# A change to a kernel

A Trainium2 kernel in raw Bass. Each change is traced through the code before it is run; then its result is given, and at the end why.

## The inputs

From the reference program:

~~~python
D_MODEL = 1024
BATCH = 1
SEQ = 256
DEPTH = 2
CHUNK = 64
N_A = DEPTH // 2
N_B = DEPTH - N_A
RET_HEADS = 4
RET_DK = D_MODEL // RET_HEADS
RET_DV = 2 * RET_DK
RET_V = RET_HEADS * RET_DV
MLA_HEADS = 8
QK_NOPE = 128
QK_ROPE = 64
V_HEAD = 128
Q_LORA = 256
KV_LORA = 128
Q_BLOCK = 128
N_EXPERTS = 16
N_GROUPS = 4
EXPERTS_PER_GROUP = N_EXPERTS // N_GROUPS
TOP_K = 2
D_EXPERT = 512
ROPE_THETA = 10000.0
EPS = 1e-6
kernel_name = "yoco_retention_mla_grouped_moe"
_drawn_inputs = setup_inputs
def setup_inputs(seed: int = 0) -> dict:
    key = jax.random.key(seed)
    ks = jax.random.split(key, 32)
    f32 = jnp.float32
    D = D_MODEL
    def nrm(k, shape, fan_in, mult=1.0):
        return jax.random.normal(k, shape, f32) * (mult * fan_in ** -0.5)
    def gain(k, shape):
        return 1.0 + 0.02 * jax.random.normal(k, shape, f32)
    offset = jax.random.randint(ks[2], (BATCH, 1), 0, 4096, dtype=jnp.int32)
    positions = offset + jnp.arange(SEQ, dtype=jnp.int32)[None, :]
    return {
        "x": jax.random.normal(ks[0], (BATCH, SEQ, D), f32),
        "c": jax.random.normal(ks[1], (BATCH, D), f32),
        "positions": positions,
        "w_mod": nrm(ks[3], (DEPTH, D, 6 * D), D, 0.5),
        "b_mod": 0.02 * jax.random.normal(ks[4], (DEPTH, 6 * D), f32),
        "norm_mix": gain(ks[5], (DEPTH, D)),
        "norm_ffn": gain(ks[6], (DEPTH, D)),
        "ret_w_in": nrm(ks[7], (N_A, D, 2 * D + 2 * RET_V), D),
        "ret_w_out": nrm(ks[8], (N_A, RET_V, D), RET_V),
        "w_mod_kv": nrm(ks[9], (D, 2 * D), D, 0.5),
        "b_mod_kv": 0.02 * jax.random.normal(ks[10], (2 * D,), f32),
        "norm_kv": gain(ks[11], (D,)),
        "mla_w_kv_a": nrm(ks[12], (D, KV_LORA + QK_ROPE), D),
        "mla_kv_norm": gain(ks[13], (KV_LORA,)),
        "mla_w_kv_b": nrm(ks[14], (KV_LORA, MLA_HEADS * (QK_NOPE + V_HEAD)), KV_LORA),
        "mla_w_q_a": nrm(ks[15], (N_B, D, Q_LORA), D),
        "mla_q_norm": gain(ks[16], (N_B, Q_LORA)),
        "mla_w_q_b": nrm(ks[17], (N_B, Q_LORA, MLA_HEADS * (QK_NOPE + QK_ROPE)), Q_LORA),
        "mla_w_o": nrm(ks[18], (N_B, MLA_HEADS * V_HEAD, D), MLA_HEADS * V_HEAD),
        "router_w": nrm(ks[19], (D, N_EXPERTS), D),
        "router_b": 0.01 * jax.random.normal(ks[20], (N_EXPERTS,), f32),
        "moe_w_gate": nrm(ks[21], (DEPTH, N_EXPERTS, D, D_EXPERT), D),
        "moe_w_up": nrm(ks[22], (DEPTH, N_EXPERTS, D, D_EXPERT), D),
        "moe_w_down": nrm(ks[23], (DEPTH, N_EXPERTS, D_EXPERT, D), D_EXPERT),
        "final_norm": gain(ks[24], (D,)),
    }
def setup_inputs(seed=0):
    import zlib
    import numpy as np
    out = dict(_drawn_inputs(seed))
    spreads = {}
    factors = {'b_mod_kv': 4.69,
     'norm_kv': 8.0,
     'mla_kv_norm': 8.0,
     'mla_q_norm': 8.0,
     'final_norm': 2.86}
    for name, (base, spread) in spreads.items():
        noise = np.random.default_rng([zlib.crc32(name.encode()), seed]).standard_normal(out[name].shape)
        drawn = base * np.exp(spread * noise) if base else spread * noise
        out[name] = __import__('jax').numpy.asarray(drawn.astype(out[name].dtype))
    for name, factor in factors.items():
        out[name] = (out[name] * factor).astype(out[name].dtype)
    return out
~~~

## The kernel

This version passes the check below. Parts that the changes do not touch are left out, as marked.

~~~python
from contextlib import ExitStack
import numpy as np
import concourse.bass as bass
from concourse import mybir
F32 = mybir.dt.float32
I32 = mybir.dt.int32
ALU = mybir.AluOpType
ACT = mybir.ActivationFunctionType
AX = mybir.AxisListType
P = 128
D = 1024
KT = D // P
SEQ = 256
# ... lines 14 to 19 left out
NE, NG, EG = 16, 4, 4
DE = 512
PAIRS = NE // 2
# ... lines 23 to 26 left out
RING = 6
# ... lines 28 to 103 left out
MOE_AT = [N_RET, N_RET + 6 * PAIRS - OUTSIDE + 6]
MLA_AT = N_RET + 6 * PAIRS - OUTSIDE
# ... lines 106 to 108 left out
def build_kernel(nc, t, out):
    with ExitStack() as ctx:
# ... lines 111 to 159 left out
        row_id = sb("row_id", [P, 1], I32)
        place_two = sb("place_two", [P, TT, 2])
        place = sb("place", [P, TT, NE])
        most = sb("most", [P, 2, PAIRS])
# ... lines 164 to 190 left out
        on, sg = acc[:, :, 0:512], acc[:, :, 512:1024]
# ... lines 192 to 201 left out
        hid = take(DE)
        hidT = take(DE).rearrange("p (k s) -> p k s", s=P)
        yg = take(D)
        parts = sil[:, 0:SEQ]
        pick = take(256).rearrange("p (t s) -> p t s", t=TT)
        pick_last = take(256).rearrange("p (t s) -> p t s", t=TT)
        pickT = take(256).rearrange("p (t s) -> p t s", t=TT)
        assert at[0] <= spare
        at[0] = kept
        hnT = take(2048).rearrange("p (k s) -> p k s", s=SEQ)
        oT = hnT
        small = take(14)
        smax = small[:, 0:6].rearrange("p (b n) -> p b n", b=3)
        ssum = small[:, 6:10].rearrange("p (b n) -> p b n", b=2)
        srec = small[:, 10:14].rearrange("p (b n) -> p b n", b=2)
        knT = take(2048).rearrange("p (k s) -> p k s", s=SEQ)
        vm = take(2048).rearrange("p (t n) -> p t n", t=TT)
        qnT = take(2048).rearrange("p (k s) -> p k s", s=SEQ)
        ckT = take(256)
        qaT = take(512).rearrange("p (k s) -> p k s", s=SEQ)
        krT = xnT[:].rearrange("p k s -> p (k s)").rearrange("p (g f s) -> p g f s", g=4, f=2)
        qrT = take(1024).rearrange("p (f g s) -> p f g s", f=2, g=2)
        mprod = acc[:].rearrange("p t d -> p (t d)").rearrange("p (i s) -> p i s", i=4)
        cn = take(256).rearrange("p (t n) -> p t n", t=TT)
        qn = xnT[:, 0:2, :]
        prob, probT = y[:, :, 0:384], y[:, :, 384:768]
        bank = [ctx.enter_context(nc.psum_tensor(f"bank{i}", [P, 512], F32)) for i in range(8)]
        mla_bank = bank[4:] + bank[:4]
        att_bank = [mla_bank[7], mla_bank[0], mla_bank[5]]
        ident = cst[:, C_IDENT:C_IDENT + P]
        tri = cst[:, C_TRI:C_TRI + P]
        ones = cst[:, C_ONES:C_ONES + P]
        slots0 = cst[:, C_SLOT:C_SLOT + SLOTS]
        outs = [nc.dram_tensor(f"outs{l}", (2 * SEQ, D), F32, kind="Internal").ap() for l in range(2)]
        def tok(tt):
            return slice(tt * P, (tt + 1) * P)
        def slot(i):
            return ring[:, i % RING, :]
        kr_w = slot(MLA_AT)[:, 2048:4096].rearrange("p (f k n) -> p f k n", f=2, k=KT)
        qr_w = slot(MLA_AT + 3)[:, 3072:4096].rearrange("p (f k n) -> p f k n", f=2, k=2)
        landed = [[sem(f"landed{f}_{i}") for i in range(RING)] for f in range(2)]
        spare_in = [sem(f"spare_in{i}") for i in range(2)]
        wo_used = sem("wo_used")
        gains_in, gains_turned, gcol_copied = (sem(n) for n in ("gains_in", "gains_turned", "gcol_copied"))
        x_in = [sem(f"x_in{i}") for i in range(TT)]
        small_in, pos_in, cst_in, decay_in, gb_in, fn_in, router_in = (
            sem(n) for n in ("small_in", "pos_in", "cst_in", "decay_in", "gb_in", "fn_in", "router_in"))
        raw_dve, raw_act = sem("raw_dve"), sem("raw_act")
        rows_turned, cols_copied, c_silu = (sem(n) for n in ("rows_turned", "cols_copied", "c_silu"))
        angles_ready, trig_ready = sem("angles_ready"), sem("trig_ready")
        dstep = sem("dstep")
        squares, meansq, roots, y_ready = (sem(n) for n in ("squares", "meansq", "roots", "y_ready"))
        y_turned, xn_dve, xn_act = sem("y_turned"), sem("xn_dve"), sem("xn_act")
        scales_ready, rows_copied, vecs_turned, vecs_ready = (
            sem(n) for n in ("scales_ready", "rows_copied", "vecs_turned", "vecs_ready"))
        mod_step, mod_sum, mod_folded, mod_stored = (
            sem(n) for n in ("mod_step", "mod_sum", "mod_folded", "mod_stored"))
        win_done, rope_mult, rope_done, v_copied, g_silu = (
            sem(n) for n in ("win_done", "rope_mult", "rope_done", "v_copied", "g_silu"))
        ret_scores, inner_ready, o_done, o_var, o_root, o_norm, yh_ready, yh_turned, yT_copied = (
            sem(n) for n in ("ret_scores", "inner_ready", "o_done", "o_var", "o_root", "o_norm",
                             "yh_ready", "yh_turned", "yT_copied"))
        mix_done, h_prod, h_ready = sem("mix_done"), sem("h_prod"), sem("h_ready")
        h_turned, ht_act, ht_dve, prep_ready, fixed_done, fixed_copied = (
            sem(n) for n in ("h_turned", "ht_act", "ht_dve", "prep_ready", "fixed_done", "fixed_copied"))
        rstd_ready, rt_sq, rt_root, logit_ready, counted = (
            sem(n) for n in ("rstd_ready", "rt_sq", "rt_root", "logit_ready", "counted"))
        logits, sig_ready, chosen_ready, ranked, bounds_ready = (
            sem(n) for n in ("logits", "sig_ready", "chosen_ready", "ranked", "bounds_ready"))
        stored = sem("stored")
        cpad_cleared, mod_parts = sem("cpad_cleared"), sem("mod_parts")
        wr_cleared, logit_parts, parts_copied = sem("wr_cleared"), sem("logit_parts"), sem("parts_copied")
        rope_w = sem("rope_w")
        ck_raw, kr_raw, qa_raw, lat_sq, lat_ms, lat_root, lat_norm, lat_turned, ckT_ready, qaT_ready = (
            sem(n) for n in ("ck_raw", "kr_raw", "qa_raw", "lat_sq", "lat_ms", "lat_root", "lat_norm",
                             "lat_turned", "ckT_ready", "qaT_ready"))
        kv_done, kv_act, kv_dve, qb_done, qb_act, qb_dve, kr_mult, kr_ready, qr_mult, qr_ready = (
            sem(n) for n in ("kv_done", "kv_act", "kv_dve", "qb_done", "qb_act", "qb_dve", "kr_mult",
                             "kr_ready", "qr_mult", "qr_ready"))
        att_masked, att_top = sem("att_masked"), sem("att_top")
# ... lines 282 to 288 stand in the diff
        placed, table_ready, picked_last, cleared, back_in, back_ready, held, row_none, zeroed = (
            sem(n) for n in ("placed", "table_ready", "picked_last", "cleared", "back_in", "back_ready", "held", "row_none", "zeroed"))
        class Count:
            def __init__(self, s):
                self.s, self.n = s, 0
            def step(self, eng, ins):
                self.n += 1
                ins.then_inc(self.s, 1)
                eng.wait_ge(self.s, self.n)
        block = ctx.enter_context(nc.Block())
        @block.sync
        def _(sp):
            def source(kind, n):
                if kind == "mod":
                    m, b = MODV[n // 2]
                    w = t["w_mod_kv"] if m == 2 else t["w_mod"][m]
                    if n < FIRST_MOD:
                        c = (1 - n % 2) * D + (n // 2) * 512
                        return w[:, c:c + 512].rearrange("(p k) n -> p k n", p=P)
                    return w[:, b * D:(b + 1) * D].rearrange("(p k) n -> p k n", p=P)[:, 4 * (n % 2):4 * (n % 2) + 4, :]
                if kind == "win":
                    b = WIN[n]
                    return t["ret_w_in"][0, :, b * 512:(b + 1) * 512].rearrange("(k p) n -> p k n", p=P)
                if kind == "wout":
                    return t["ret_w_out"][0, n * 512:(n + 1) * 512, :].rearrange("(p k) n -> p k n", p=P)
                if kind == "kva":
                    return t["mla_w_kv_a"].rearrange("(p k) n -> p k n", p=P)
                if kind == "qa":
                    return t["mla_w_q_a"][0].rearrange("(p k) n -> p k n", p=P)
                if kind == "kvb":
                    return t["mla_w_kv_b"].rearrange("(k p) n -> p k n", p=P)
                if kind == "qb":
                    return t["mla_w_q_b"][0].rearrange("(k p) n -> p k n", p=P)
                n = int(kind[2])
                return t["mla_w_o"][0, n * 512:(n + 1) * 512, :].rearrange("(k p) n -> p k n", p=P)
            def load(i, src, halves=(0, 1)):
                if len(src.shape) == 4:
                    dst = slot(i).rearrange("p (a k n) -> p a k n", a=2, k=2)
                    for f in halves:
                        sp.dma_start(dst[:, f], src[:, f]).then_inc(landed[f][i % RING], 16)
                    return
                k, n = src.shape[1], src.shape[2]
                dst = slot(i)[:, 0:k * n].rearrange("p (k n) -> p k n", k=k)
                for f in halves:
                    ks, ns = slice(0, k), slice(f * n // 2, (f + 1) * n // 2)
                    if k > 1:
                        ks, ns = slice(f * k // 2, (f + 1) * k // 2), slice(0, n)
                    sp.dma_start(dst[:, ks, ns], src[:, ks, ns]).then_inc(landed[f][i % RING], 16)
            def matrix(l, pair, j):
                w = t[("moe_w_gate", "moe_w_up", "moe_w_down")[j // 2]][l]
                w = w[bass.ds(pair * 2 + j % 2, 1)]
                if j < 4:
                    return w.rearrange("e (p k) n -> p (e k) n", p=P)
                return w.rearrange("e (a p k) n -> p (e a) k n", p=P, a=2)
            def released(i):
                kind, n = STREAM[i] if i < N_RET else (MLA_ITEMS[i - MLA_AT], 0)
                s, v = {"mod": (mod_sum, n + 1), "win": (win_done, 2 * n + 2), "wout": (wo_used, n + 1),
                        "kva": (kr_raw, 1), "qa": (qa_raw, 1), "kvb": (kv_done, 8), "qb": (qb_done, 6),
                        "wo0": (wo_used, 4), "wo1": (mix_done, 8)}[kind]
                if (kind, n) == ("wout", 3):
                    s, v = mix_done, 4
                sp.wait_ge(s, v)
            sp.dma_start(rows[0:1, :], t["c"]).then_inc(small_in, 16)
            sp.dma_start(rows[1:13, :], t["b_mod"].rearrange("l (r c) -> (l r) c", c=D)).then_inc(small_in, 16)
            for tt in range(TT):
                sp.dma_start(h[:, tt, :], t["x"][0, tok(tt), :]).then_inc(x_in[tt], 16)
            def first(kind, n, halves=(0, 1)):
                load(AT[(kind, n)], source(kind, n), halves)
            first("mod", 0)
            first("mod", 1)
            first("win", 0, (0,))
            first("win", 1, (0,))
            first("mod", 2)
            released(0)
            first("mod", 3)
            first("win", 2, (0,))
            for r in range(EARLY):
                first("win", r, (1,))
            for i in range(AT[("win", EARLY)], N_RET):
                kind, n = STREAM[i]
                released(i - RING)
                load(i, source(kind, n))
            for l in range(2):
# ... lines 372 to 388 left out
                def reload(i, pair, begun):
                    for f in range(2):
                        sp.wait_ge((S["gate_half"], S["gate_done"])[f], begun)
                        for j in range(2):
                            load(i + j, matrix(l, pair, j), (f,))
                    for j in range(2, 4):
                        freed(j, begun)
                        load(i + j, matrix(l, pair, j))
                    freed(4, begun)
                    for f in range(2):
                        for j in range(4, 6):
                            load(i + j, matrix(l, pair, j), (f,))
                def freed(j, begun):
                    if j == 0:
                        sp.wait_ge(S["gate_done"], begun)
                    if j == 2:
                        sp.wait_ge(S["up_done"], begun * 2)
                    if j == 4:
                        sp.wait_ge(S["down_done"], begun * 2)
                begun = sp.value_load(bounds[l][0:1, 1:2], min_val=1, max_val=ROUNDS * PAIRS * (l + 1))
                for f in range(2):
                    sp.wait_ge((S["gate_half"], S["gate_done"])[f], begun)
                    for j in (2, 3):
                        load(base + 4 + j, matrix(l, 1, j), (f,))
                sp.wait_ge(S["up_done"], begun * 2)
# ... lines 414 to 420 left out
                begun = sp.value_load(bounds[l][0:1, 2:3], min_val=1, max_val=ROUNDS * PAIRS * (l + 1))
                for f in range(2):
                    sp.wait_ge((S["gate_half"], S["gate_done"])[f], begun)
                    for j in (2, 3):
                        load(base + 8 + j, matrix(l, 2, j), (f,))
                sp.wait_ge(S["up_done"], begun * 2)
# ... lines 427 to 433 left out
                begun = sp.value_load(bounds[l][0:1, 3:4], min_val=1, max_val=ROUNDS * PAIRS * (l + 1))
# ... lines 435 to 441 left out
                with sp.Fori(4, PAIRS) as pair:
                    begun = sp.value_load(bounds[l][0:1, bass.ds(pair, 1)], min_val=1, max_val=ROUNDS * PAIRS * (l + 1))
                    reload(base + 14, pair, begun)
                if l == 0:
                    total = sp.value_load(bounds[l][0:1, PAIRS:PAIRS + 1], min_val=PAIRS, max_val=ROUNDS * PAIRS * (l + 1))
# ... lines 447 to 454 left out
        def _(pe):
            def arrived(i, extra=None, halves=(0, 1)):
                v = 16 * (i // RING + 1)
                for f in halves:
                    pe.wait_ge(landed[f][i % RING], v if extra is None else extra * 16 + v)
# ... lines 460 to 572 left out
            for r in range(EARLY, 12):
# ... lines 574 to 577 left out
                pair = (bank[0], bank[1]) if r % 2 == 0 else (bank[2], bank[3])
# ... lines 579 to 584 left out
                if r < 4:
                    for b in range(2):
                        for f in range(2):
                            c = (2 * b + f) * P
                            for k in range(KT):
                                ins = pe.matmul(pair[b][:, f * SEQ:(f + 1) * SEQ], w[:, k, c:c + P], xnT[:, k, :],
                                                start=(k == 0), stop=(k == KT - 1))
                        ins.then_inc(win_done, 1)
                else:
                    for tt in range(TT):
                        for k in range(KT):
                            ins = pe.matmul(pair[tt][:], xnT[:, k, tok(tt)], w[:, k, :],
# ... lines 597 to 666 left out
            def experts(l):
# ... lines 668 to 715 left out
                if l == 0:
                    pe.sem_inc(S["info_done"], 1)
                def rounds(pair, begin, end, here, w, last=False):
                    chosen_slots = pick_last if last else pick
                    with pe.Fori(begin, end) as u:
                        pe.wait_ge(S["picked"], u + pair + (PAIRS - 1) * l + (0 if last else 1))
                        for k in range(KT):
# ... lines 723 to 728 left out
                            if k % 4 == 3:
                                ins.then_inc(S["gathered"], 1)
# ... lines 731 to 734 left out
                        for tt in range(TT):
                            ins = pe.matmul(bank[6][:, SEQ:SEQ + 4], chosen_slots[:, tt, :], table[:, tt, :, bass.ds(pair * 2, 2)],
                                            start=(tt == 0), stop=(tt == TT - 1))
                        ins.then_inc(S["info_done"], 1)
                        here(0, 0)
                        here(1, 0)
                        pe.wait_ge(S["xg_dve"], u + 1)
                        for k in range(KT):
                            if k == KT // 2:
                                here(0, 1)
                                here(1, 1)
                                pe.wait_ge(S["xg_act"], u + 1)
# ... lines 747 to 749 left out
                            if k == KT // 2 - 1:
                                ins.then_inc(S["gate_half"], 1)
                        ins.then_inc(S["gate_done"], 1)
# ... lines 753 to 777 left out
                        up(0, range(KT)).then_inc(S["up_done"], 1)
                        up(1, range(KT // 2))
                        turn_hidden(0)
                        up(1, range(KT // 2, KT)).then_inc(S["up_done"], 1)
                        here(4, 0)
                        here(5, 0)
                        pe.wait_ge(S["info_ready"], u + 1)
# ... lines 785 to 823 left out
                def bound(at, least):
                    return pe.value_load(bounds[l][0:1, at], min_val=least, max_val=ROUNDS * PAIRS * (l + 1))
                rounds(0, bound(slice(0, 1), 0) if l else 0, bound(slice(1, 2), 1), here0, w0)
                rounds(1, bound(slice(1, 2), 1), bound(slice(2, 3), 1),
                       lambda j, f: arrived(base + 4 + j, halves=(f,)), lambda j, k: in_ring(base + 4 + j, j, k))
                rounds(2, bound(slice(2, 3), 1), bound(slice(3, 4), 1), here2, w2)
                with pe.Fori(3, PAIRS - 1) as pair:
                    begin = bound(bass.ds(pair, 1), 1)
                    end = bound(bass.ds(pair + 1, 1), 1)
                    rounds(pair, begin, end, lambda j, f: arrived(base - 4 + j, pair, (f,)),
                           lambda j, k: in_ring(base - 4 + j, j, k))
                pe.wait_ge(picked_last, 2 * l + 2)
                rounds(PAIRS - 1, bound(slice(PAIRS - 1, PAIRS), PAIRS - 1), bound(slice(PAIRS, PAIRS + 1), PAIRS),
                       lambda j, f: arrived(base - 4 + j, PAIRS - 1, (f,)), lambda j, k: in_ring(base - 4 + j, j, k), last=True)
# ... lines 838 to 911 left out
            def scores(hd):
# ... lines 913 to 915 left out
                for tt in range(TT):
                    o = b[:, 0:P] if tt == 0 else b[:, P:P + SEQ]
                    keys = slice(0, P * (tt + 1))
# ... lines 919 to 969 left out
        def _(act):
# ... lines 971 to 986 left out
            def squares_of(n):
                m = n // 2
                if m:
                    l = m - 1
                    total = act.value_load(bounds[l][0:1, PAIRS:PAIRS + 1], min_val=PAIRS, max_val=ROUNDS * PAIRS * (l + 1))
# ... lines 992 to 1058 left out
            def experts(l):
# ... lines 1060 to 1085 left out
                def round_of(u, last):
                    act.wait_ge(S["gathered"], u * 2 + 2)
# ... lines 1088 to 1092 left out
                    ins.then_inc(S["xg_act"], 1)
                    act.wait_ge(S["info_done"], u + 2)
                    act.wait_ge(S["yg_ready"], u * 2 + 2)
                    act.wait_ge(S["row_ready"], u + l + 2)
                    if last:
                        A(pickT.rearrange("p t s -> p (t s)"), bank[6][:, 0:SEQ], ACT.Copy)
                    for e in range(2):
                        r = slice(e * 64, (e + 1) * 64)
                        ins = A(info[r, :], bank[6][r, SEQ + e:SEQ + 4:2], ACT.Copy)
                    ins.then_inc(S["info_ready"], 1)
                    act.wait_ge(S["gate_done"], u + 1)
# ... lines 1104 to 1106 left out
                def bound(i, least):
                    return act.value_load(bounds[l][0:1, i:i + 1], min_val=least, max_val=ROUNDS * PAIRS * (l + 1))
                with act.Fori(bound(0, 0) if l else 0, bound(PAIRS - 1, PAIRS - 1)) as u:
                    round_of(u, False)
                with act.Fori(bound(PAIRS - 1, PAIRS - 1), bound(PAIRS, PAIRS)) as u:
# ... lines 1112 to 1138 left out
            def head_exp(hd):
# ... lines 1140 to 1143 left out
                for tt in range(TT):
                    s = slice(0, P) if tt == 0 else slice(P, P + SEQ)
# ... lines 1146 to 1166 left out
        def _(dve):
            own = Count(dstep)
            def inverse_rms(n, tt):
                one = slice(tt, tt + 1)
# ... lines 1171 to 1213 left out
            def first_scales(f):
                k = slice(4 * f, 4 * f + 4)
# ... lines 1216 to 1238 left out
            first = 6.28125
            second = float(np.float32(round((2 * np.pi - first) * 2 ** 22) / 2 ** 22))
            third = float(2 * np.pi - first - second)
            own.step(dve, dve.scalar_tensor_tensor(rem, turns, -first, ang, ALU.mult, ALU.add))
# ... lines 1243 to 1249 left out
            def mod_main(m):
# ... lines 1251 to 1254 left out
                for f in range(2):
                    dve.wait_ge(landed[f][i % RING], 16 * (i // RING + 1))
# ... lines 1257 to 1282 left out
            for m in (2, 3):
# ... lines 1284 to 1286 left out
                for k in range(KT):
                    if k % 4 == 0:
                        dve.wait_ge(landed[k // 4][i % RING], 16 * (i // RING + 1))
# ... lines 1290 to 1371 left out
            def mixed(l, banks):
                def weighted(i):
                    tt, n = i // 2, i % 2
                    s = slice(n * 512, (n + 1) * 512)
# ... lines 1376 to 1385 left out
                s = slice(512, 1024)
                dve.tensor_tensor(h[:, 1, s], h[:, 1, s], acc[:, 1, s], ALU.add).then_inc(h_ready, 1)
            def experts(l):
# ... lines 1389 to 1434 left out
                over = cmp1[0:1, 0:PAIRS * (ROUNDS - 1)].rearrange("p (g r) -> p g r", g=PAIRS)
                own.step(dve, dve.tensor_tensor(over, most[0:1, 0, :].unsqueeze(2).to_broadcast([1, PAIRS, ROUNDS - 1]),
                                                cst[0:1, C_OVER:C_OVER + ROUNDS - 1].unsqueeze(1).to_broadcast([1, PAIRS, ROUNDS - 1]), ALU.is_gt))
                own.step(dve, dve.tensor_reduce(most[0:1, 1, :], over, AX.X, ALU.add))
                own.step(dve, dve.tensor_tensor_scan(boundf[:, 1:PAIRS + 1], cst[0:1, C_ONES:C_ONES + PAIRS], most[0:1, 1, :], boundf[:, 0:1],
# ... lines 1440 to 1450 left out
                dve.tensor_tensor(pick.rearrange("p t (e s) -> p t e s", e=2), slots0.unsqueeze(1).unsqueeze(1).to_broadcast(four),
                                  place[:, :, 0:2].unsqueeze(3).to_broadcast(four), ALU.is_equal).then_inc(S["picked"], 1)
# ... lines 1453 to 1470 left out
                def round_of(u, last):
                    dve.wait_ge(S["gathered"], u * 2 + 1)
# ... lines 1473 to 1477 left out
                    ins.then_inc(S["xg_dve"], 1)
                    dve.wait_ge(S["sil_ready"], u + 1)
                    for f in range(2):
                        s = slice(f * 256, (f + 1) * 256)
                        dve.wait_ge(S["up_done"], u * 2 + f + 1)
# ... lines 1483 to 1486 left out
                    dve.wait_ge(S["info_ready"], u + 1)
                    dve.wait_ge(S["scattered"], u * 16 + 16 * (l + 1))
                    for n2 in range(2):
                        s = slice(n2 * 512, (n2 + 1) * 512)
# ... lines 1491 to 1496 left out
                def bound(i, least):
                    return dve.value_load(bounds[l][0:1, i:i + 1], min_val=least, max_val=ROUNDS * PAIRS * (l + 1))
                with dve.Fori(bound(0, 0) if l else 0, bound(PAIRS - 1, PAIRS - 1)) as u:
                    round_of(u, False)
                with dve.Fori(bound(PAIRS - 1, PAIRS - 1), bound(PAIRS, PAIRS)) as u:
                    round_of(u, True)
                if l == 0:
                    own.step(dve, dve.tensor_copy(boundf[:, 0:1], boundf[:, PAIRS:PAIRS + 1]))
# ... lines 1505 to 1526 left out
                dve.tensor_scalar(qaT[:, j, :], mla_bank[0][:, j * SEQ:(j + 1) * SEQ], lat_gain[:, 1 + j:2 + j], None, ALU.mult).then_inc(qaT_ready, 1)
            for b in (2, 4):
                dve.wait_ge(kv_done, b)
                dve.tensor_copy(knT[:, 2 * (b - 1):2 * b, :], mla_bank[b][:].rearrange("p (k s) -> p k s", k=2)).then_inc(kv_dve, 1)
            for b in (1, 3):
                dve.wait_ge(kv_done, 4 + b + 1)
                dve.tensor_copy(vm[:, b // 2, 512:1024], mla_bank[(5, 6, 7, 0)[b]][:]).then_inc(kv_dve, 1)
            dve.wait_ge(kr_ready, 5)
            for f in range(2):
                dve.wait_ge(qb_done, 1 + f)
                for i in range(2):
                    w = trig[:, 1, i:i + 1, :].to_broadcast([P, 2, SEQ])
                    dve.tensor_tensor(mprod[:, 2 * f + i, :].rearrange("p (f s) -> p f s", f=2),
                                      mla_bank[5 + f][:].rearrange("p (f s) -> p f s", f=2), w, ALU.mult).then_inc(qr_mult, 1)
            for b in (2, 4):
                dve.wait_ge(qb_done, 2 + b)
                dve.tensor_copy(qnT[:, 2 * (b - 1):2 * b, :], mla_bank[b][:].rearrange("p (k s) -> p k s", k=2)).then_inc(qb_dve, 1)
            def head_max(hd):
                b = att_bank[hd % 3]
                m = smax[:, hd % 3, :]
                dve.wait_ge(att_score, hd + 1)
                if hd >= 3:
                    dve.wait_ge(att_exp, 2 * (hd - 2))
                for s in (slice(CH, P), slice(P + 3 * CH, P + 4 * CH)):
                    dve.tensor_scalar(b[0:CH, s], b[0:CH, s], -3e38, None, ALU.add).then_inc(att_masked, 1)
                for tt, s in enumerate((slice(0, P), slice(P, P + SEQ))):
                    dve.wait_ge(att_masked, 2 * hd + tt + 1)
                    dve.tensor_reduce(m[:, tt:tt + 1], b[:, s], AX.X, ALU.max).then_inc(att_top, 1)
                dve.wait_ge(att_top, 2 * hd + 2)
                dve.tensor_scalar(m, m, -SOFT, None, ALU.mult).then_inc(att_max, 1)
            def head_scale(hd):
                dve.wait_ge(att_exp, 2 * (hd + 1))
                own.step(dve, dve.reciprocal(srec[:, hd % 2, :], ssum[:, hd % 2, :]))
                for tt, s in enumerate((slice(0, P), slice(P, P + SEQ))):
                    dve.tensor_scalar(prob[:, hd % 2, s], prob[:, hd % 2, s], srec[:, hd % 2, tt:tt + 1], None,
                                      ALU.mult).then_inc(att_prob, 1)
            head_max(0)
            head_max(1)
            for hd in range(MH):
                head_scale(hd)
                if hd + 2 < MH:
                    head_max(hd + 2)
            mixed(1, (1, 2, 3, 4))
            experts(1)
            dve.wait_ge(fn_in, 16)
            for tt in range(TT):
                inverse_rms(4, tt)
                dve.scalar_tensor_tensor(acc[:, tt, :], h[:, tt, :], rstd[:, tt:tt + 1], gate[:, 0, :],
                                         ALU.mult, ALU.mult).then_inc(h_ready, 1)
        @block.gpsimd
        def _(pool):
            pool.memset(cpad[:].rearrange("p k n -> p (k n)"), 0.0).then_inc(cpad_cleared, 1)
            pool.memset(wr[:].rearrange("p k n -> p (k n)"), 0.0).then_inc(wr_cleared, 1)
            for n in range(8):
                pool.wait_ge(rope_mult, n + 1)
                r, b = n // 2, n % 2
                dst = (qT, kT)[r % 2]
                k = 4 * (r // 2) + 2 * b
                pool.tensor_tensor(dst[:, k, :], prod[:, 0, 0:SEQ], prod[:, 1, SEQ:2 * SEQ], ALU.subtract)
                pool.tensor_tensor(dst[:, k + 1, :], prod[:, 1, 0:SEQ], prod[:, 0, SEQ:2 * SEQ], ALU.add).then_inc(rope_done, 1)
            def into_h(s):
                for i in range(3):
                    tt, n = i // 2, i % 2
                    c = slice(n * 512, (n + 1) * 512)
                    pool.wait_ge(h_prod, 4 * s + i + 1)
                    pool.tensor_tensor(h[:, tt, c], h[:, tt, c], acc[:, tt, c], ALU.add).then_inc(h_ready, 1)
            def router_rows(l):
                for tt in range(TT):
                    pool.wait_ge(rstd_ready, 3 * l + 1 + 2 * tt)
                    pool.tensor_scalar(y[:, tt, :].rearrange("p (k j) -> p j k", k=KT), h[:, tt, :].rearrange("p (j k) -> p j k", k=KT),
                                       rstd[:, tt:tt + 1], None, ALU.mult).then_inc(y_ready, 1)
            def experts(l):
                def hold(s, value):
                    pool.wait_ge(s, value)
                    pool.sem_inc(held, 1)
                def pick_of(dst, slots, places):
                    for tt in range(TT):
                        for e in range(2):
                            ins = pool.tensor_scalar(dst[:, tt, e * SLOTS:(e + 1) * SLOTS], slots,
                                                     places[:, tt, e:e + 1], None, ALU.is_equal)
# ... lines 1607 to 1613 stand in the diff
                    hold(S["info_done"], u + 2)
                    hold(S["slots_ready"], PAIRS * l + pair + u + 1)
                    pool.tensor_scalar(slot_id[:], slot_id[:], float(SLOTS), None, ALU.add).then_inc(S["slots_ready"], 1)
                    hold(S["slots_ready"], PAIRS * l + pair + u + 2)
                    pick_of(pick, slot_id[:], place_two).then_inc(S["picked"], 1)
                    hold(S["picked"], (PAIRS - 1) * l + pair + u + 2)
                def rows_out(u):
# ... lines 1621 to 1628 stand in the diff
                if l == 0:
                    pool.memset(yg, 0.0).then_inc(S["row_ready"], 1)
                pool.memset(part[:, 0, :], 0.0).then_inc(zeroed, 1)
                pool.wait_ge(bounds_ready, l + 1)
                pool.wait_ge(placed, l + 1)
                pool.tensor_copy(slot_id[:], slots0)
                pool.tensor_copy(place_two[:], place[:, :, 0:2]).then_inc(S["slots_ready"], 1)
                pick_of(pick_last, slots0, place[:, :, NE - 2:NE]).then_inc(picked_last, 1)
                pool.tensor_scalar(slot_last[:], slots0, float(SLOTS), None, ALU.add).then_inc(picked_last, 1)
# ... lines 1638 to 1650 stand in the diff
                    pool.tensor_copy(slot_id[:], slots0)
                    pool.tensor_copy(place_two[:], place[:, :, bass.ds(pair * 2, 2)]).then_inc(S["slots_ready"], 1)
                    hold(S["slots_ready"], PAIRS * l + pair + begin + 1)
                    pick_of(pick, slot_id[:], place_two).then_inc(S["picked"], 1)
# ... lines 1655 to 1664 stand in the diff
                    pool.dma_start(h[:], outs[l].rearrange("(t p f) n -> f p t n", p=P, f=2)[f], accum_op=ALU.add).then_inc(back_in, 16)
                    pool.wait_ge(back_in, 32 * l + 16 * (f + 1))
                with pool.Fori(bound(slice(PAIRS - 1, PAIRS), PAIRS - 1), bound(slice(PAIRS, PAIRS + 1), PAIRS)) as u:
                    hold(S["info_done"], u + 2)
                    pick_of(pick_last, slot_last[:], place[:, :, NE - 2:NE]).then_inc(S["picked"], 1)
                    hold(S["picked"], (PAIRS - 1) * l + PAIRS - 1 + u + 1)
                    pool.tensor_scalar(slot_last[:], slot_last[:], float(SLOTS), None, ALU.add).then_inc(S["slots_ready"], 1)
                    hold(S["slots_ready"], PAIRS * l + PAIRS - 1 + u + 1)
                    pool.sem_inc(S["row_ready"], 1)
                    scatter(part[:, 0, :], row_id[:, 0:1], S["scattered"])
                    hold(S["scattered"], u * 16 + 16 * (l + 2))
                pool.sem_inc(S["slots_ready"], 1)
            into_h(0)
            router_rows(0)
            experts(0)
            kva = slot(MLA_AT)[:, 0:KT * 192].rearrange("p (k n) -> p k n", k=KT)
            for f in range(2):
                pool.wait_ge(landed[f][MLA_AT % RING], 16 * (MLA_AT // RING + 1))
            for f in range(2):
                src = kva[:, :, KVL + f * HALF:KVL + (f + 1) * HALF]
                pool.tensor_copy(kr_w[:, f].rearrange("p k (c n) -> p k c n", c=4),
                                 src.unsqueeze(2).to_broadcast([P, KT, 4, HALF])).then_inc(rope_w, 1)
            qb = slot(MLA_AT + 3)[:, 0:3072].rearrange("p (k h n) -> p k h n", k=2, h=MH)
            for f in range(2):
                pool.wait_ge(landed[f][(MLA_AT + 3) % RING], 16 * ((MLA_AT + 3) // RING + 1))
            for f in range(2):
                pool.tensor_copy(qr_w[:, f].rearrange("p k (h n) -> p k h n", h=MH),
                                 qb[:, :, :, NOPE + f * HALF:NOPE + (f + 1) * HALF]).then_inc(rope_w, 1)
            pool.wait_ge(kr_mult, 2)
            pool.wait_ge(lat_turned, 2)
            pool.memset(xnT[:].rearrange("p k s -> p (k s)"), 0.0).then_inc(kr_ready, 1)
            pool.wait_ge(kr_ready, 1)
            for g in range(4):
                q = slice(32 * g, 32 * g + 32)
                pool.tensor_tensor(krT[q, g, 0, :], mprod[q, 0, 0:SEQ], mprod[q, 1, SEQ:2 * SEQ], ALU.subtract)
                pool.tensor_tensor(krT[q, g, 1, :], mprod[q, 1, 0:SEQ], mprod[q, 0, SEQ:2 * SEQ], ALU.add).then_inc(kr_ready, 1)
            pool.wait_ge(qr_mult, 4)
            pool.tensor_tensor(qrT[:, 0, :, :].rearrange("p g s -> p (g s)"), mprod[:, 0, :], mprod[:, 3, :], ALU.subtract).then_inc(qr_ready, 1)
            pool.tensor_tensor(qrT[:, 1, :, :].rearrange("p g s -> p (g s)"), mprod[:, 1, :], mprod[:, 2, :], ALU.add).then_inc(qr_ready, 1)
            into_h(1)
            router_rows(1)
            experts(1)
_INS = ["x", "c", "positions", "w_mod", "b_mod", "norm_mix", "norm_ffn", "ret_w_in", "ret_w_out", "w_mod_kv",
        "b_mod_kv", "norm_kv", "mla_w_kv_a", "mla_kv_norm", "mla_w_kv_b", "mla_w_q_a", "mla_q_norm", "mla_w_q_b",
        "mla_w_o", "router_w", "router_b", "moe_w_gate", "moe_w_up", "moe_w_down", "final_norm"]
def kernel(**inputs):
    import concourse.bacc as bacc
    from concourse.bass_utils import run_bass_kernel_spmd as run
    nc = bacc.Bacc("TRN2", target_bir_lowering=False, num_devices=1, dynamic_dma_scratch_size=1024)
    arrays = {"constants": constants()}
    arrays.update({name: np.ascontiguousarray(inputs[name]) for name in _INS})
    args = {name: nc.dram_tensor(f"in_{name}", a.shape, mybir.dt.from_np(a.dtype), kind="ExternalInput").ap()
            for name, a in arrays.items()}
    out = nc.dram_tensor("out", (1, SEQ, D), F32, kind="ExternalOutput").ap()
    build_kernel(nc, args, out)
    r = run(nc, [{f"in_{name}": a for name, a in arrays.items()}], core_ids=[0])
    return r.results[0]["out"]
~~~

## The check

Each version is built for the chip and then run in the instruction-level simulator with its race detector on. The run must end, and the outputs must be finite and agree with the reference within bounds. A version can fail by a data race, a semaphore race, a deadlock, NaN or inf, wrong values, a read of memory that it has not written, or a refusal by the build. The simulator fills memory that was never written with NaN and refuses most reads of bytes that still belong to an earlier tile.

## Change 1, to the kernel above

~~~diff
--- before.py
+++ after.py
@@ -282,7 +282,7 @@
         att_score, att_max, att_exp, att_prob, prob_turned, probT_ready, att_o, oT_ready = (
             sem(n) for n in ("att_score", "att_max", "att_exp", "att_prob", "prob_turned",
                              "probT_ready", "att_o", "oT_ready"))
-        MOE = ["slots_ready", "picked", "info_done", "info_ready", "row_ready", "scattered", "gathered", "xg_dve", "xg_act", "gate_half", "gate_done", "up_done",
+        MOE = ["slots_ready", "picked", "info_done", "info_ready", "row_ready", "scattered", "issued", "gathered", "xg_dve", "xg_act", "gate_half", "gate_done", "up_done",
                "sil_ready", "hid_ready", "hid_turned", "hidT_act", "hidT_dve", "down_done", "yg_ready",
                "comb_done", "h_added"]
         S = {n: sem(n) for n in MOE}
@@ -1607,7 +1607,7 @@
                     return ins
                 def scatter(src, ids, landed):
                     pool.indirect_dma_start(out=outs[l], out_offset=bass.IndirectOffsetOnAxis(ap=ids, axis=0), in_=src,
-                                            in_offset=None, bounds_check=2 * SEQ - 1, oob_is_err=False).then_inc(landed, 16)
+                                            in_offset=None, bounds_check=2 * SEQ - 1, oob_is_err=False, engine_sem=S["issued"]).then_inc(landed, 16)
                 def bound(at, least):
                     return pool.value_load(bounds[l][0:1, at], min_val=least, max_val=ROUNDS * PAIRS * (l + 1))
                 def next_slots(u, pair):
@@ -1621,8 +1621,10 @@
                     hold(S["row_ready"], u + l + 2)
                     hold(S["yg_ready"], u * 2 + 2)
                     scatter(yg, row_id[:, 0:1], S["scattered"])
+                    hold(S["issued"], u + 5 * (l + 1))
+                def row_ids(u):
+                    pool.wait_ge(cleared, 64 * (l + 1))
                     hold(S["scattered"], u * 16 + 16 * (l + 1))
-                def row_ids(u):
                     hold(S["info_ready"], u + 1)
                     pool.tensor_scalar(row_id[:], info[:, 0:1], float(NO_ROW), None, ALU.add).then_inc(S["row_ready"], 1)
                 pool.tensor_scalar(row_id[:], ones[:, 0:1], float(NO_ROW), None, ALU.mult).then_inc(S["row_ready"], 1)
@@ -1638,13 +1640,18 @@
                 pool.wait_ge(picked_last, 2 * l + 2)
                 pool.wait_ge(back_ready, l + 1)
                 pool.wait_ge(zeroed, l + 1)
+                def issue_done(j):
+                    if l:
+                        hold(S["issued"], bound(slice(0, 1), PAIRS) + 5 + j)
+                    else:
+                        pool.wait_ge(S["issued"], j)
                 for j in range(2 * TT):
                     scatter(part[:, 0, :], back_id[:, j // 2, j % 2:j % 2 + 1], cleared)
-                    pool.wait_ge(cleared, 64 * l + 16 * (j + 1))
+                    issue_done(j + 1)
                 with pool.Fori(bound(slice(0, 1), 0) if l else 0, bound(slice(1, 2), 1)) as u:
                     rows_out(u)
+                    next_slots(u, 0)
                     row_ids(u)
-                    next_slots(u, 0)
                 with pool.Fori(1, PAIRS - 1) as pair:
                     begin = bound(bass.ds(pair, 1), 1)
                     end = bound(bass.ds(pair + 1, 1), 1)
@@ -1655,10 +1662,11 @@
                     hold(S["picked"], (PAIRS - 1) * l + pair + begin + 1)
                     with pool.Fori(begin, end) as u:
                         rows_out(u)
+                        next_slots(u, pair)
                         row_ids(u)
-                        next_slots(u, pair)
                 first = bound(slice(PAIRS - 1, PAIRS), PAIRS - 1)
                 rows_out(first)
+                hold(S["scattered"], first * 16 + 16 * (l + 1))
                 pool.tensor_scalar(row_id[:], ones[:, 0:1], float(NO_ROW), None, ALU.mult).then_inc(row_none, 1)
                 pool.wait_ge(row_none, l + 1)
                 for f in range(2):
~~~

### Trace

1. The diff, hunk by hunk.
- Hunk 1 adds the semaphore `issued` to `MOE`, so `S["issued"]` exists before any use.
- Hunk 2 passes `engine_sem=S["issued"]` to every indirect scatter into `outs[l]`.
- Hunk 3 makes `rows_out` end on `issued`. The `scattered` hold moves to `row_ids`, behind a wait on `cleared`.
- Hunk 4 replaces the wait after each clear by `issue_done` and puts `next_slots` before `row_ids` in pair 0.
- Hunk 5 makes the same swap for the middle pairs and adds an explicit `scattered` hold after `rows_out(first)`.

2. Do the `issued` counts agree with the scatters, at one increment each? In layer 0 the clears give 1, 2, 3, 4, and `issue_done(j + 1)` waits for exactly these. Round u=0 adds one: 5, against `u + 5*(l+1)` = 5. Round u=7 gives 12, against 12. With F = `first`, `rows_out(first)` makes F+5, against F+5. The last loop scatters once for each u from F to T-1, where T is the layer's total. It ends at T+5.

3. Layer 1 begins at `bound(slice(0, 1), PAIRS)`, which is T because `boundf[:, 0:1]` is copied from `boundf[:, PAIRS:PAIRS+1]`. The clears give T+6 to T+9, and the code waits for T+5+j with j from 1 to 4. Its first round u=T gives T+10, against u+10. A middle round u=T+6 gives T+16, against T+16. No wait is early or unreachable. The last-loop scatters have no `issued` wait, but each is followed by a hold on `scattered`, and all increments come from one queue's instructions in turn.

4. Does `cleared` still mean what it should? Layer 0 posts 4 × 16 = 64, and `row_ids` waits for 64. Layer 1 reaches 128 and waits for 128. The Trainium skill's DMA page warns that several transfers in flight on one semaphore make intermediate values meaningless. Here only the full sum is waited for, so every clear must have landed. Later trips pass at once.

5. Can a clear overwrite a real row? The clears are no longer waited for before `rows_out` of the layer's first round. What does that scatter write? `row_id` was set from `ones * NO_ROW`, and `row_ready` is held at `u + l + 2`: 2 for u=0, after the two increments of layer 0. With `bounds_check=2 * SEQ - 1, oob_is_err=False`, `NO_ROW` is evidently meant to be out of range, as the last loop also uses it; its definition is left out. So this scatter lands nothing in `outs[l]`. The first real ids are written by `row_ids`, after `pool.wait_ge(cleared, 64 * (l + 1))`. The first real scatter is therefore behind all four clears.

In layer 1, u=T starts with `row_id` again at `NO_ROW`, under `row_ready` T+3: 2 + T + 1 increments.

6. May the four clears overlap one another? Each uses one column `back_id[:, j // 2, j % 2:j % 2 + 1]`, and there are four columns of 128 ids. The later read `"(t p f) n -> f p t n"` has the same t, f, p decomposition. If ids are distinct, the writes are disjoint, and order between them is immaterial. The code that writes `back_id` is left out. All four write zeros from `part[:, 0, :]`, which `zeroed` guards, so even an overlap could not alter values. A detector that charged each scatter with the whole of `outs[l]` would nevertheless report the overlap as a race; the printed lines do not settle its granularity. This remains the main doubt.

7. Are real scatters still ordered with one another? Round u scatters, then `row_ids(u)` holds `scattered` at 16u+16 in layer 0 before writing `row_id`. Round u+1 scatters only after that write's `row_ready`. For layer 1, u=T waits 16T+32: layer 0 made 16(T+1) and one more scatter makes 16(T+2). That agrees. Neither `yg` nor `row_id` loses a guard: DVE waits `scattered` at the same value before a new `yg`, and Pool rewrites `row_id` only after the hold.

8. Does `rows_out(first)` keep its order? It has no `row_ids`, so the removed wait would expose `row_id` and the read of `outs[l]`. The added `hold(S["scattered"], first * 16 + 16 * (l + 1))` restores it before both. `cleared` was waited for in earlier rounds, of which the bounds imply at least one in each pair.

9. Does the swap harm `pick`, `slot_id` or `place_two`? `next_slots(u)` first holds `info_done` at u+2. In layer 0, PE gives 1 initially and one more per round, so u=0 yields 2. That increment sits on the last info matmul. The TensorE page states that MATMULs complete in program order, so the earlier gathers and any transpose of `pick` are finished. Lines 753–777 and 785–823 are left out; the printed ones there show no later reader of `pick`. The old order also waited for `info_ready`, which protects `info`, not `pick`. `row_ids` still holds `info_ready` before reading `info`.

The writes within `next_slots` are separated by `slots_ready` and `picked` holds. At a pair change, `slot_id` is rewritten after the last `picked` hold.

10. Can the early `picked` cause a cycle or let PE run ahead? PE reaches the next round only after its own `info_ready` wait at u+1. ACT's `info_ready` for round u needs `info_done` u+2, `yg_ready` 2u+2 and `row_ready` u+l+2. All exist before `row_ids(u)`: `row_ready` comes from round u-1. So Pool's u=0 trip runs scatter, `issued` 5, `info_done` 2, `picked`, `cleared` 64, `scattered` 16, `info_ready` 1, `row_ready` 3. Nothing in that chain waits on a later Pool step. The middle trip is alike. In the last pair PE waits for `picked_last` and the same `picked` counts as before.

ACT overwrites `info` in round u+1 only after `row_ready` u+l+3, which follows the read in `row_ids(u)`. The swap leaves that intact.

11. Do `back_id` and `part` outlive the overlapped clears? Pool's `cleared` wait precedes the first `row_ids`, hence every later `row_ready`, and ACT's next `info_ready` to DVE follows. Layer 1's rewrites come after that chain. `part` is zeroed by Pool itself long after.

12. Is the descriptor space enough? `dynamic_dma_scratch_size=1024` is small, and up to five scatters of 128 rows may now be in flight. Issue is gated one at a time, but the Trainium skill does not say how a full ring is handled for this size. Nothing printed shows an overflow. The legality of `engine_sem` also rests on the builder; as a compute-side increment of one it suits the counts of step 2.

13. Weighing. Counts, buffer reuse and cross-engine waits all close. The riskiest new access is the first scatter of each layer beside four open clears; `pool.wait_ge(cleared, 64 * (l + 1))` ahead of the first real `row_id` closes it, given that `NO_ROW` drops all rows. The remaining risk is a race reported on `outs[l]` if scatters are judged by the whole tensor. The forecast is a pass, with a data race as the alternative.

Verdict before the run: it passes the check (chance of passing: 66 in 100).

### Result

The version passed the check. It also gave the right result on a Trainium2 chip.

## Why change 1 passed

A near version failed with a data race:

~~~text
RaceCondition: Single-core race (core 0)
WRITE(row_id) without proper synchronization with prior op READ(row_id) that updates scattered to 16, but this WRITE only waited on scattered >= 0.
Prior Instruction I-4886 :  PL DMACopy out=[dt.float32@outs0_set:[[1024, 512], [1, 1024]]] in=[dt.float32@arena_set+3584:[[11520, 128], [1, 1024]], dt.int32@row_id_set:[[1, 128], [1, 1]], R[Pool_val_511_4884]] queue=qPoolDynamic mode=Copy oob_is_err=False cce_op=AluOpType.bypass single_packet=False ant_dge_precooked=False  update:S[scattered]+=16 update:S[issued]++1
[cut]
~~~

From that version to this one:

~~~diff
--- before.py
+++ after.py
@@ -1623,6 +1623,7 @@
                     scatter(yg, row_id[:, 0:1], S["scattered"])
                     hold(S["issued"], u + 5 * (l + 1))
+                def row_ids(u):
                     pool.wait_ge(cleared, 64 * (l + 1))
-                def row_ids(u):
+                    hold(S["scattered"], u * 16 + 16 * (l + 1))
                     hold(S["info_ready"], u + 1)
                     pool.tensor_scalar(row_id[:], info[:, 0:1], float(NO_ROW), None, ALU.add).then_inc(S["row_ready"], 1)
@@ -1650,6 +1651,6 @@
                 with pool.Fori(bound(slice(0, 1), 0) if l else 0, bound(slice(1, 2), 1)) as u:
                     rows_out(u)
+                    next_slots(u, 0)
                     row_ids(u)
-                    next_slots(u, 0)
                 with pool.Fori(1, PAIRS - 1) as pair:
                     begin = bound(bass.ds(pair, 1), 1)
@@ -1662,6 +1663,6 @@
                     with pool.Fori(begin, end) as u:
                         rows_out(u)
+                        next_slots(u, pair)
                         row_ids(u)
-                        next_slots(u, pair)
                 first = bound(slice(PAIRS - 1, PAIRS), PAIRS - 1)
                 rows_out(first)
~~~

The easiest place to break is `row_id`. `rows_out` now ends on `hold(S["issued"], u + 5 * (l + 1))`, and its scatter may still be reading `row_id` then. The code keeps this right with `hold(S["scattered"], u * 16 + 16 * (l + 1))` in `row_ids`, ahead of the `pool.tensor_scalar(row_id[:], ...)` that rewrites the ids. For the first round that is 16 = one scatter's full increment.

The near version lacks that line: after `issued` and `cleared` only `info_ready` stands before the rewrite. Its message reports a WRITE of `row_id` against a READ "that updates scattered to 16", with a wait of only `scattered >= 0`. The reader I-4886 increments `issued` too, so the message shows that `issued` does not order the read. I-4886 writes `outs0` and brings `scattered` to 16, so it is the first round's scatter in layer 0. The writer is not named; it is likely the `tensor_scalar` in `row_ids`.

The deciding rule is the DMA page's: only the full completion increment shows that a transfer has finished. DVE's own wait on `scattered` comes after `info_ready`, so it cannot order Pool's rewrite.

The swap may still overlap `next_slots` with the scatter, since it writes neither `row_id` nor `yg`.

The trace in hindsight. The forecast was right. Step 7 decided it, with 16u+16 in layer 0 and 16T+32 in layer 1; both recount, as do the `issued` values of steps 2 and 3 and the `row_ready` count of step 5.

The result settles step 6: the open clears raised no race, although the message prints all 512 rows of `outs0` as a scatter's `out`. It also settles step 12 for these inputs: `engine_sem` built, and up to five open scatters ran, on the chip as well.

Steps 5, 6, 9, 11 and 12 rested on left-out lines or a guess: `NO_ROW`, `back_id`, other readers of `pick`, other users of `part`, the ring. Step 8's "at least one in each pair" leans on the left-out bounds. Step 13 named the clears as riskiest; the near run failed on `row_id`.

To carry over. When a wait on a DMA's completion is relaxed to a wait on its issue, find the next write to every buffer that the DMA reads, its offset list included, and check that a wait for the full completion count still stands before it.
